# A change to a kernel

A Trainium2 kernel in Tile for eight cores. Each change is traced through the code before it is run; then its result is given, and at the end why.

## The inputs

From the reference program:

~~~python
D_MODEL = 2048
BATCH = 1
SEQ = 512
DEPTH = 1
D_MIX = D_MODEL
D_LRU = D_MIX // 2
D_RWKV = D_MIX - D_LRU
LRU_HEADS = 4
LRU_HEAD_DIM = D_LRU // LRU_HEADS
CONV_WIDTH = 4
LRU_C = 8.0
RWKV_HEAD_DIM = 64
RWKV_HEADS = D_RWKV // RWKV_HEAD_DIM
W_LORA = 64
A_LORA = 64
G_LORA = 160
RWKV_PROJ_W = 3 * D_RWKV + W_LORA + A_LORA + G_LORA
IN_W = 2 * D_LRU + RWKV_PROJ_W
D_FF = -(-8 * D_MODEL // (3 * 256)) * 256
N_MOD = 6
RMS_EPS = 1e-6
GN_EPS = 64e-5
L2_EPS = 1e-12
kernel_name = "hybrid_rglru_rwkv7_adaln_layer"
_IN_SPLITS = [D_LRU, 2 * D_LRU]
_RWKV_SPLITS = [int(s) for s in np.cumsum([D_RWKV, D_RWKV, D_RWKV, W_LORA, A_LORA])]
_first_inputs = setup_float32
~~~

The reference program's inputs, by name, type and shape, before any split over the cores:

~~~text
x: bfloat16 [1, 512, 2048]
c: bfloat16 [1, 2048]
w_ada: bfloat16 [1, 2048, 12288]
b_ada: bfloat16 [1, 12288]
norm_mix_g: bfloat16 [1, 2048]
w_in: bfloat16 [1, 2048, 5408]
conv_w: bfloat16 [1, 4, 1024]
conv_b: bfloat16 [1, 1024]
lru_wa: bfloat16 [1, 4, 256, 256]
lru_ba: bfloat16 [1, 1024]
lru_wx: bfloat16 [1, 4, 256, 256]
lru_bx: bfloat16 [1, 1024]
lru_lambda: bfloat16 [1, 1024]
rwkv_mu: bfloat16 [1, 3360]
rwkv_w0: bfloat16 [1, 1024]
rwkv_w2: bfloat16 [1, 64, 1024]
rwkv_a0: bfloat16 [1, 1024]
rwkv_a2: bfloat16 [1, 64, 1024]
rwkv_g2: bfloat16 [1, 160, 1024]
rwkv_k_k: bfloat16 [1, 1024]
rwkv_k_a: bfloat16 [1, 1024]
rwkv_r_k: bfloat16 [1, 16, 64]
rwkv_ln_g: bfloat16 [1, 1024]
rwkv_ln_b: bfloat16 [1, 1024]
w_out: bfloat16 [1, 2048, 2048]
norm_ffn_g: bfloat16 [1, 2048]
w_gu: bfloat16 [1, 2048, 11264]
w_down: bfloat16 [1, 5632, 2048]
final_norm_g: bfloat16 [2048]
~~~

## The kernel

This version passes the check below. Parts that the changes do not touch are left out, as marked.

~~~python
import concourse.bass as bass
from concourse import mybir
BF = mybir.dt.bfloat16
F32 = mybir.dt.float32
ACT = mybir.ActivationFunctionType
OP = mybir.AluOpType
AX = mybir.AxisListType
R8 = ("core_a", "core_b", "hbm")
GRP = [list(range(8))]
P = 128
T = 512
EXPM = -0.6065306597126334
K = 1024
def input_shard_spec():
    row = (None, R8)
    return {
        "norm_mix_g": row, "norm_ffn_g": row, "final_norm_g": (R8,),
        "conv_b": row, "lru_ba": row, "lru_bx": row, "lru_lambda": row,
        "rwkv_w0": row, "rwkv_a0": row, "rwkv_k_k": row, "rwkv_k_a": row,
        "rwkv_ln_g": row, "rwkv_ln_b": row,
        "conv_w": (None, None, R8), "rwkv_r_k": (None, R8, None),
        "rwkv_w2": (None, None, R8), "rwkv_a2": (None, None, R8), "rwkv_g2": (None, None, R8),
# ... lines 23 to 25 left out
    }
def bc(ap, shape):
    return ap.broadcast_to(shape)
def kernel(tc, ins, outs):
    nc = tc.nc
    v, s, g, pe, sy = nc.vector, nc.scalar, nc.gpsimd, nc.tensor, nc.sync
    ds = bass.ds
    with (
        tc.sbuf_pool(name="big", bufs=1) as big,
        tc.sbuf_pool(name="cst", bufs=1) as cst,
        tc.psum_pool(name="ps", bufs=1) as psp,
    ):
        EN = mybir.EngineType
        ms = tc.manual_schedule(engines={EN.Activation, EN.SP, EN.Pool})
        ms.__enter__()
        cnt = [0]
        def B(i, shape=None, dt=F32):
            cnt[0] += 1
            return psp.tile(shape or [P, 512], dt, name=f"b{i}_{cnt[0]}", offset=i * 2 * K)
        def L(shape, dt, name, off):
            return big.tile(shape, dt, name=name, offset=int(off * K))
# ... lines 47 to 54 left out
        wk = L([P, 16, P], BF, "wk", 73.5)
        wr = L([P, 16, P], BF, "wr", 77.5)
        wv = L([P, 16, P], BF, "wv", 81.5)
        wlru = L([P, 16, P], BF, "wlru", 85.5)
        wgt = L([P, 16, P], BF, "wgt", 89.5)
        ya = L([P, 8, T], BF, "ya", 94)
        yb = L([P, 8, T], BF, "yb", 102)
# ... lines 62 to 64 left out
        idf = cst.tile([P, P], F32, name="idf")
        idb = cst.tile([P, P], BF, name="idb")
        nidb = cst.tile([P, P], BF, name="nidb")
        bdb = cst.tile([P, P], BF, name="bdb")
        cent = cst.tile([P, P], BF, name="cent")
        bd64 = cst.tile([P, P], BF, name="bd64")
        onb = cst.tile([P, P], BF, name="onb")
        onf = cst.tile([P, P], F32, name="onf")
        mk2 = cst.tile([P, 2, P], BF, name="mk2")
        mkn = cst.tile([P, P], BF, name="mkn")
        v.memset(onf[:], 1.0)
        v.memset(onb[:], 1.0)
        g.affine_select(out=idf[:], in_=onf[:], pattern=[[1, P]], compare_op=OP.is_equal, fill=0.0, base=0, channel_multiplier=-1)
        for i, cmp in enumerate((OP.is_gt, OP.is_ge)):
            g.affine_select(out=mk2[:, i], in_=onb[:], pattern=[[1, P]], compare_op=cmp, fill=0.0, base=0, channel_multiplier=-1)
        g.affine_select(out=mkn[:], in_=onb[:], pattern=[[-1, P]], compare_op=OP.is_gt, fill=0.0, base=0, channel_multiplier=1)
        pid = nc.partition_id()
        DEP = mybir.DependencyInfo(mybir.DependencyClass.Sync, mybir.DependencyReason.DATA)
        iname = lambda i: getattr(i, "ins", i).name
        raw = lambda i: getattr(i, "ins", i)
        lds = []
        def ld(dst, src, after=(), depth=3):
            i = sy.dma_start(out=dst, in_=src)
            for a_ in after:
                tc.add_manual_dep(raw(i), iname(a_), DEP, reason="order")
            if len(lds) >= depth:
                tc.add_manual_dep(raw(i), iname(lds[-depth]), DEP, reason="throttle")
            lds.append(i)
            return i
        def ldt(dst, src, **kw):
            return sy.dma_start(out=dst, in_=src)
        tokt = cst.tile([1, 16], F32, name="tokt")
        ntok = [0]
        def token():
            i = g.memset(tokt[:, ntok[0]:ntok[0] + 1], 0.0)
            ntok[0] += 1
            return i
        cT = cst.tile([P, 16], BF, name="cT")
        sy.dma_start(out=cT[:], in_=ins["c"][0].rearrange("(p k) -> p k", k=16))
        nrow = cst.tile([4, P], BF, name="nrow")
# ... lines 105 to 110 left out
        brow = cst.tile([6, 256], BF, name="brow")
        sy.dma_start(out=brow[:], in_=ins["b_ada"][0].rearrange("(m c) -> m c", m=6)[:, ds(pid * 256, 256)])
        xin = ins["x"][0].rearrange("(a p) f -> p a f", p=P)
        row2 = cst.tile([14, P], BF, name="row2")
# ... lines 115 to 121 left out
        win = ins["w_in"][0].rearrange("(k p) c -> p k c", p=P)
        def wload(w_, o_, after=(), n=2):
            e_ = 16 // n
            for q in range(n):
                ld(w_[:, q * e_:(q + 1) * e_], win[:, q * e_:(q + 1) * e_, ds(pid * P + o_, P)], after)
        w2p = cst.tile([P, P], BF, name="w2p")
        a2p = cst.tile([P, P], BF, name="a2p")
        g2a = cst.tile([P, P], BF, name="g2a")
        g2b = cst.tile([P, P], BF, name="g2b")
        row3 = cst.tile([7, P], BF, name="row3")
        wa_ = cst.tile([P, 2, P], BF, name="wa_")
        wx_ = cst.tile([P, 2, P], BF, name="wx_")
        xown = cst.tile([P, 4, 256], BF, name="xown")
        fgb = cst.tile([P, 256], BF, name="fgb")
        gfb = cst.tile([P, 256], BF, name="gfb_b")
# ... lines 137 to 146 left out
        mAK = cst.tile([P, 2, 64], BF, name="mAK")
        mAB = cst.tile([P, 2, 64], BF, name="mAB")
        mPN = cst.tile([P, 64], BF, name="mPN")
        id2 = cst.tile([P, 64], BF, name="id2")
# ... lines 151 to 157 left out
        gne = cst.tile([P, 1], F32, name="gne")
        rme = cst.tile([P, 1], F32, name="rme")
        v.memset(gne[:], 64e-5)
        v.memset(rme[:], 1e-6)
        nhf = cst.tile([P, 1], F32, name="nhf")
        v.memset(nhf[:], -0.5)
        gsa = cst.tile([P, 8, 2, 2], F32, name="gsa")
        shfa = cst.tile([P, 8, 2], BF, name="shfa")
        lo_s = cst.tile([P, 3, 64], BF, name="lo_s")
# ... lines 167 to 169 left out
        def bcast(cx, dst, src, pat, sm):
            inc = cx.remote_dma_broadcast_einops(dst, src, remote_sem=sm, repeat=pat)
            cx.wait_inc(sm, inc, acquire=[dst])
        cs = cst.tile([P, 16], BF, name="cs")
        s.activation(cs[:], cT[:], ACT.Silu)
        s.preload_act_table_set("sigmoid_and_others")
        ssq = cst.tile([64, 2], F32, name="ssq")
        rsx = cst.tile([64, 1], F32, name="rsx")
# ... lines 178 to 193 left out
        col1 = cst.tile([P, 16], F32, name="col1")
# ... lines 195 to 203 left out
        mod4 = cst.tile([P, 2, 2], F32, name="mod4")
        v.tensor_tensor(mod4[:], pa[:, 0:4].rearrange("p (m t) -> p m t", m=2), bada[:, 0:2], OP.add)
        gs = cst.tile([P, 2, 2], F32, name="gs")
# ... lines 207 to 219 left out
        for k in range(16):
            G_ = gsa[:, k // 2, 0, k % 2:k % 2 + 1]
            S_ = gsa[:, k // 2, 1, k % 2:k % 2 + 1]
# ... lines 223 to 225 left out
            else:
                s.activation(o_, xnA[:, :, k], ACT.Identity, bias=S_, scale=G_)
        wa2 = L([P, 16, 4, 256], BF, "wa2", 0)
        rec_cm = tc.sbuf_pool(name="rec", bufs=1)
        rec = rec_cm.__enter__()
        def h1(n):
            return rec.tile([P, T], BF, tag="h1", bufs=10, name=n)
        def R_(shape, dt, n):
            return rec.tile(shape, dt, name=n)
        def l2(n):
            return rec.tile([P, T], F32, tag="l2", bufs=5, name=n)
        prf = cst.tile([P, 24], F32, name="prf")
        pr2 = B(6)
        pe.matmul(pr2[:, 0:14], lhsT=row2[:], rhs=idb[0:14, 0:14], start=True, stop=True)
        v.tensor_copy(prf[:, 0:14], pr2[:, 0:14])
        omu = cst.tile([P, 6], F32, name="omu")
        v.tensor_scalar(omu[:], prf[:, 0:6], -1.0, 1.0, OP.mult, OP.add)
        ka1 = cst.tile([P, 1], F32, name="ka1")
        v.tensor_scalar(ka1[:], prf[:, 7:8], -1.0, 1.0, OP.mult, OP.add)
        def pc(i):
            return prf[:, i:i + 1]
        MU, KK, KA, W0, A0, CW, CB, BA, BX, LAM, LNG, LNB, RKP = 0, 6, 7, 8, 9, 10, 14, 15, 16, 17, 18, 19, 20
        def proj(w_, p_, ks):
            for k in ks:
                pe.matmul(p_[:], lhsT=w_[:, k], rhs=hT[:, k, 2:514], start=k == 0, stop=k == 15)
        def mix(src, i, out, tmp):
            s.activation(tmp[:], src[:], ACT.Identity, scale=omu[:, i:i + 1])
            v.tensor_copy(out[:, 0:1], tmp[:, 0:1])
            v.scalar_tensor_tensor(out[:, 1:T], src[:, 0:T - 1], pc(MU + i), tmp[:, 1:T], OP.mult, OP.add)
        mixA = L([P, T], F32, "mixA", 35)
        mixB = L([P, T], F32, "mixB", 37)
        rn = L([P, T], F32, "rn", 39)
        sw = L([P, T], F32, "sw", 41)
# ... lines 259 to 261 left out
        v.memset(cm[:].rearrange("p (c t) -> p c t", t=64)[:, :, 0:1], 0.0)
        E3p = R_([P, 8, 66], BF, "E3p")
        v.memset(E3p[:, :, 0:1], 1.0)
        v.tensor_copy(hown[:], hT[:, :, ds(pid * 64 + 1, 65)])
        plo = B(0)
# ... lines 267 to 271 left out
        lm2 = L([P, 3, 64], F32, "lm2", 38)
        v.tensor_tensor(lm[:], plo3[:, :, 1:65], bc(omu[:, 3:6].unsqueeze(2), [P, 3, 64]), OP.mult)
        v.tensor_tensor(lm2[:], plo3[:, :, 0:64], bc(prf[:, 3:6].unsqueeze(2), [P, 3, 64]), OP.mult)
        v.tensor_tensor(lm[:], lm[:], lm2[:], OP.add)
        s.activation(lo_s[0:64, 0], lm[0:64, 0], ACT.Tanh)
        s.activation(lo_s[:, 1:3], lm[:, 1:3], ACT.Sigmoid)
        v.tensor_copy(lo_s[64:128, 0], lm[64:128, 0])
        bcast(cc, lo_all[:], lo_s[:], "R p a t -> S p a R t", sem[1])
        t1k = token()
        pk = B(1)
        proj(wk, pk, range(16))
        for q in range(2):
            ld(wv[:, 8 * q:8 * q + 8], win[:, 8 * q:8 * q + 8, ds(pid * P + 4096, P)], (t1k,) if q else ())
        ldt(g2a[:], ins["rwkv_g2"][0][0:128], depth=4)
        ldt(g2b[96:128], ins["rwkv_g2"][0][128:160], depth=5)
        wload(wlru, 0)
        for i, n in enumerate(("conv_b", "lru_ba", "lru_bx", "lru_lambda")):
            ldt(row3[i:i + 1], ins[n][0:1], depth=4 + i)
        ldt(row3[4:5], ins["rwkv_ln_g"][0:1], depth=4)
        ldt(row3[5:6], ins["rwkv_ln_b"][0:1], depth=4)
        ldt(row3[6:7], ins["rwkv_r_k"][0].rearrange("h k -> (h k)").unsqueeze(0), depth=4)
        wload(wr, 2048)
        wload(wgt, 1024)
        ldt(wa_[:], ins["lru_wa"][0, 0].rearrange("(k p) c -> p k c", p=P), depth=4)
        ldt(wx_[:], ins["lru_wx"][0, 0].rearrange("(k p) c -> p k c", p=P), depth=4)
        km = h1("km")
        mix(pk, 1, km, mixA)
        kkr = L([P, T], BF, "kkr", 46)
        v.tensor_scalar(kkr[:], km[:], pc(KK), None, OP.mult)
        sq = L([P, T], BF, "sq", 47)
        v.tensor_tensor(sq[:], kkr[:], kkr[:], OP.mult)
        lo_f = [lo_all[:, i].rearrange("p r t -> p (r t)") for i in range(3)]
        pw, pav = B(2), B(3)
        pe.matmul(pw[:], lhsT=w2p[:], rhs=lo_f[0], start=True, stop=True)
        pe.matmul(pav[:], lhsT=a2p[:], rhs=lo_f[0], start=True, stop=True)
        s.activation(sw[:], pw[:], ACT.Sigmoid, bias=pc(W0))
        av = h1("av")
        s.activation(av[:], pav[:], ACT.Sigmoid, bias=pc(A0))
        s.preload_act_table_set("natural_log_exp_and_others")
        v.tensor_tensor_scan(Gp[:], cm[:], sw[:], 0.0, OP.mult, OP.add)
        psq = B(5)
        pe.matmul(psq[:], lhsT=bdb[:], rhs=sq[:], start=True, stop=True)
        v.tensor_scalar(rn[:], psq[:], 1e-24, None, OP.max)
        s.activation(rn[:], rn[:], ACT.Ln)
        s.activation(rn[:], rn[:], ACT.Exp, scale=-0.5)
        E2 = h1("E2")
        s.activation(E3p[:, :, 1:65], Gp[:].rearrange("p (c t) -> p c t", t=64), ACT.Exp, scale=EXPM)
        s.activation(E2[:], Gp[:], ACT.Exp, scale=-EXPM)
        eG = R_([P, 8], F32, "eG")
        s.activation(eG[:], Gp[:].rearrange("p (c t) -> p c t", t=64)[:, :, 63], ACT.Exp, scale=EXPM)
        c8 = lambda t_: t_[:].rearrange("p (c t) -> p c t", t=64)
        al = h1("al")
        v.tensor_tensor(al[:], kkr[:], rn[:], OP.mult)
        ar = R_([P, 2, 8, 64], BF, "ar")
        bh = h1("bh")
        v.tensor_tensor(bh[:], al[:], av[:], OP.mult)
        v.tensor_tensor(ar[:, 0], c8(al), E3p[:, :, 0:64], OP.mult)
        v.tensor_tensor(bh[:], bh[:], E2[:], OP.mult)
        kp = h1("kp")
        kh = h1("kh")
        g.tensor_scalar(kp[:], av[:], pc(KA), ka1[:], OP.mult, OP.add)
        g.tensor_tensor(kp[:], kp[:], km[:], OP.mult)
        v.tensor_tensor(kh[:], kp[:], E2[:], OP.mult)
        def low(n):
            return tc.high_priority(offset=-n)
        vm = R_([P, T], BF, "vm")
        pv = B(4)
        proj(wv, pv, range(16))
        mix(pv, 2, vm, mixA)
        pg = B(6)
        gT = R_([P, T], BF, "gT")
        with low(100):
            pe.matmul(pg[:], lhsT=g2a[:], rhs=lo_f[1], start=True, stop=False)
            pe.matmul(pg[:], lhsT=g2b[:], rhs=lo_f[2], start=False, stop=True)
        s.copy(gT[:], pg[:])
        AB1 = R_([P, 2, 4, 64], BF, "AB1")
        AK = R_([P, 2, 2, 4, 64], BF, "AK")
        def rot(n):
            return rec.tile([P, 2, 4, 64], BF, tag=n, bufs=2, name=n)
        def tsl(c):
            return slice(c * 64, c * 64 + 64)
        hsl = [slice(0, 64), slice(64, 128)]
        m4 = lambda m_: bc(m_.unsqueeze(1).unsqueeze(1), [P, 2, 4, 64])
        pp4 = lambda p_, w: p_[:, :, w * 256:w * 256 + 256].rearrange("p h (j t) -> p h j t", j=4)
        pPP = B(2, [P, 2, 512])
        PN, PT0 = rot("PN"), R_([P, 2, 4, 64], BF, "PT0")
        def pair(dst, w, lf, rf):
            for j in range(4):
                for a in range(2):
                    c = 2 * j + a
                    for h in range(2):
                        pe.matmul(dst[hsl[a], h, w * 256 + j * 64:w * 256 + j * 64 + 64], lhsT=lf(h, c), rhs=rf(h, c), start=True, stop=True)
        f_al = lambda h, c: ar[hsl[h], 0, c]
        f_rr = lambda h, c: ar[hsl[h], 1, c]
        f_bh = lambda h, c: bh[hsl[h], tsl(c)]
        f_kh = lambda h, c: kh[hsl[h], tsl(c)]
        pair(pPP, 0, f_al, f_bh)
        pair(pPP, 1, f_bh, f_al)
        v.tensor_tensor(PN[:], pp4(pPP, 0), m4(mPN[:]), OP.mult)
        v.tensor_tensor(PT0[:], pp4(pPP, 1), m4(mAB[:, 0]), OP.mult)
        TTb = rot("TTb")
        v.tensor_tensor(TTb[:], PT0[:], m4(id2[:]), OP.add)
        pAK0 = B(0, [P, 2, 512])
        pair(pAK0, 0, f_kh, f_al)
        plru, pr3, pgt, pr = B(7), B(5), B(5), B(6)
        with low(100):
            pe.matmul(pr3[:, 0:7], lhsT=row3[:], rhs=idb[0:7, 0:7], start=True, stop=True)
            v.tensor_copy(prf[:, 14:21], pr3[:, 0:7])
            hb = cst.tile([P, 2], F32, name="hb")
            v.tensor_scalar(hb[:], prf[:, 15:17], 0.5, None, OP.mult)
        with low(200):
            proj(wlru, plru, range(16))
        with low(350):
            proj(wr, pr, range(16))
        with low(500):
            proj(wgt, pgt, range(16))
        uf = l2("uf")
        ub = h1("ub")
        rk, rm, gl = h1("rk"), h1("rm"), R_([P, T], BF, "gl")
        rkb = cst.tile([P, P], BF, name="rkb")
        g.tensor_scalar(rkb[:], bdb[:], pc(RKP), None, OP.mult)
        g.tensor_scalar(gl[:], gT[:], pc(LNG), 0.0, OP.mult, OP.add)
        def conv():
            v.tensor_scalar(uf[:], plru[:], pc(CW + 3), pc(CB), OP.mult, OP.add)
            for k in range(3):
                d = 3 - k
                v.scalar_tensor_tensor(uf[:, d:T], plru[:, 0:T - d], pc(CW + k), uf[:, d:T], OP.mult, OP.add)
        vt = R_([P, 4, P], BF, "vt")
        btok = R_([P, 4, P], BF, "btok")
        ktok = R_([P, 4, P], BF, "ktok")
        RA = R_([P, 4, 2, 2, 64], BF, "RA")
        pTT = B(2, [P, 512])
        pe.matmul(pTT[:], lhsT=idb[:], rhs=TTb[:].rearrange("p h j t -> p (h j t)"), start=True, stop=True, skip_group_check=True)
        PT = PT0
        for st in range(1, 6):
            pPn = B(4)
            pPt = B(3) if st < 5 else None
            for h in range(2):
                for j in range(4):
# ... lines 411 to 413 left out
            if pPt is not None:
                for h in range(2):
                    for j in range(4):
                        o_ = slice((h * 4 + j) * 64, (h * 4 + j) * 64 + 64)
                        for a in range(2):
                            pe.matmul(pPt[hsl[a], o_], lhsT=PN[hsl[a], h, j], rhs=PT[hsl[a], h, j], start=True, stop=True)
            nPN = rot("PN")
            v.tensor_copy(nPN[:].rearrange("p h j t -> p (h j t)"), pPn[:])
            PN = nPN
            if pPt is not None:
                nPT = rot("PT")
                s.copy(nPT[:].rearrange("p h j t -> p (h j t)"), pPt[:])
                PT = nPT
            for h in range(2):
                for j in range(4):
                    o_ = slice((h * 4 + j) * 64, (h * 4 + j) * 64 + 64)
                    for a in range(2):
                        pe.matmul(pTT[hsl[a], o_], lhsT=PN[hsl[a], h, j], rhs=TTb[hsl[a], h, j], start=False, stop=True,
                                  skip_group_check=True)
            TTb = rot("TTb")
            s.copy(TTb[:].rearrange("p h j t -> p (h j t)"), pTT[:])
            if st == 1:
                v.tensor_tensor(AK[:, 0], pp4(pAK0, 0), m4(mAK[:, 0]), OP.mult)
                pbt = B(0)
# ... lines 438 to 441 left out
                for j in range(4):
                    pe.matmul(pbt[:, j * P:(j + 1) * P], lhsT=ar[:, 0, 2 * j:2 * j + 2].rearrange("p c t -> p (c t)"), rhs=idb[:],
                              start=True, stop=True)
                v.tensor_copy(RA[:, :, :, 0], pbt[:].rearrange("p (j h x) -> p j h x", j=4, h=2))
            if st == 2:
# ... lines 447 to 450 left out
                lt = cst.tile([P, 8], F32, name="lt")
# ... lines 452 to 469 left out
                tu_ = token()
            if st == 3:
                pbt = B(0)
                for j in range(4):
                    pe.matmul(pbt[:, j * P:(j + 1) * P], lhsT=kh[:, j * P:(j + 1) * P], rhs=idb[:], start=True, stop=True)
                s.copy(ktok[:].rearrange("p j x -> p (j x)"), pbt[:])
                pak = B(1)
                for j in range(4):
                    for h in range(2):
                        o_ = slice((j * 2 + h) * 64, (j * 2 + h) * 64 + 64)
                        for a in range(2):
                            pe.matmul(pak[hsl[a], o_], lhsT=AK[hsl[a], 0, h, j], rhs=vt[hsl[a], j, h * 64:h * 64 + 64], start=True, stop=True)
                v.tensor_copy(RA[:, :, :, 1], pak[:].rearrange("p (j h x) -> p j h x", j=4, h=2))
            if st == 4:
                mix(pr, 0, rm, mixB)
                v.tensor_tensor(ar[:, 1], c8(rm), E3p[:, :, 1:65], OP.mult)
                g.tensor_tensor(rk[:], rm[:], kp[:], OP.mult)
                cc.wait_inc(sem[2], uinc, acquire=[u_all[:]])
                s.preload_act_table_set("gelu_apprx_tanh_and_others")
        wo_in = ins["w_out"][0].rearrange("(k p) c -> p k c", p=P)
        ld(wout[:, 0:8], wo_in[:, 0:8], (tu_,))
        for m in range(3):
            for q in range(2):
                ld(wa2[:, 8 * q:8 * q + 8, m], wada[:, 8 * q:8 * q + 8, 2 + m, ds(pid * 256, 256)])
        ld(xown[:], xin[:, :, ds(pid * 256, 256)])
        ld(wout[:, 8:16], wo_in[:, 8:16])
        ldt(fgb[:], ins["final_norm_g"].rearrange("(o f) -> o f", o=1).broadcast_to([P, 256]), depth=4)
        ldt(gfb[:], ins["b_ada"][0:1, ds(pid * 256 + 5 * 2048, 256)].broadcast_to([P, 256]), depth=4)
        pX = B(3, [P, 4, 2, 128])
        Xb = R_([P, 4, 2, 2, 64], BF, "Xb")
        for j in range(4):
            for h in range(2):
                for a in range(2):
                    pe.matmul(pX[hsl[a], j, h], lhsT=TTb[hsl[a], h, j], rhs=RA[hsl[a], j, h].rearrange("p w x -> p (w x)"),
                              start=True, stop=True)
        for gi in range(2):
            (s.copy if gi == 0 else v.tensor_copy)(
                Xb[:, 2 * gi:2 * gi + 2].rearrange("p j h w x -> p j h (w x)"), pX[:, 2 * gi:2 * gi + 2])
        pP1 = B(6, [P, 2, 512])
        pair(pP1, 0, f_bh, f_rr)
        pair(pP1, 1, f_kh, f_rr)
        pMN = B(0, [P, 2, 2, 4, 64])
        MT = R_([P, 4, 2, 64], BF, "MT")
        ND = R_([P, 4, 2, 64], F32, "ND")
        RT = R_([P, 4, 2, 64], BF, "RT")
        for j in range(4):
            for h in range(2):
                for a in range(2):
                    W_, XV = Xb[hsl[a], j, h, 0], Xb[hsl[a], j, h, 1]
                    bk, kk_ = btok[hsl[a], j, hsl[h]], ktok[hsl[a], j, hsl[h]]
                    vv = vt[hsl[a], j, hsl[h]]
                    pe.matmul(pMN[hsl[h], a, 0, j], lhsT=W_, rhs=bk, start=True, stop=True)
                    pe.matmul(pMN[hsl[h], a, 1, j], lhsT=bk, rhs=XV, start=True, stop=False)
                    pe.matmul(pMN[hsl[h], a, 1, j], lhsT=kk_, rhs=vv, start=False, stop=True)
        e4 = eG[:].rearrange("p (j a) -> p a j", a=2)
        ja = lambda t_: t_[:].rearrange("p j a x -> p a j x")
        s.copy(ja(MT), pMN[:, :, 0])
        v.tensor_tensor(ja(ND), pMN[:, :, 1], bc(e4.unsqueeze(3), [P, 2, 4, 64]), OP.mult)
        NDc = ND[:].rearrange("p j a x -> p (j a) x")
        MTc = MT[:].rearrange("p j a x -> p (j a) x")
        RTc = RT[:].rearrange("p j a x -> p (j a) x")
        Sb = rec.tile([P, 64], BF, tag="Sb", bufs=8, name="Sb")
        v.tensor_copy(Sb[:], NDc[:, 0])
        DD = cst.tile([P, 8], F32, name="DD")
        v.tensor_tensor(DD[:, 0:7], eG[:, 0:7], eG[:, 1:8], OP.mult)
        def ft(n):
            return rec.tile([P, 64], F32, tag=n, bufs=2, name=n)
        qD = ft("qD")
        v.scalar_tensor_tensor(qD[:], NDc[:, 0], eG[:, 1:2], NDc[:, 1], OP.mult, OP.add)
        Sbs = [None, Sb]
        for c in range(1, 7):
            pS = B(2 + c % 2)
            for h in range(2):
                pe.matmul(pS[hsl[h], 0:64], lhsT=MTc[hsl[h], c], rhs=Sb[hsl[h]], start=True, stop=True)
            Sb = rec.tile([P, 64], BF, tag="Sb", bufs=8, name="Sb")
            Sbs.append(Sb)
            if c < 6:
                ee = ft("ee")
                v.scalar_tensor_tensor(ee[:], qD[:], eG[:, c + 1:c + 2], NDc[:, c + 1], OP.mult, OP.add)
            v.scalar_tensor_tensor(Sb[:], pS[:, 0:64], eG[:, c:c + 1], qD[:], OP.mult, OP.add)
            if c < 6:
                qD = ft("qD")
                v.scalar_tensor_tensor(qD[:], pS[:, 0:64], DD[:, c:c + 1], ee[:], OP.mult, OP.add)
            if c == 1:
                v.tensor_tensor(AB1[:], pp4(pP1, 0), m4(mAB[:, 1]), OP.mult)
                pRT = B(0, [P, 2, 512])
                for j in range(4):
                    for h in range(2):
                        for a in range(2):
                            pe.matmul(pRT[hsl[h], a, j * 64:j * 64 + 64], lhsT=Xb[hsl[a], j, h, 0], rhs=AB1[hsl[a], h, j], start=True, stop=True)
                v.tensor_tensor(ja(RT), pRT[:, :, 0:256].rearrange("p a (j t) -> p a j t", j=4),
                                ar[:, 1].rearrange("p (j a) t -> p a j t", a=2), OP.add)
                v.tensor_tensor(AK[:, 1], pp4(pP1, 1), m4(mAK[:, 1]), OP.mult)
        ysq = h1("ysq")
        rs = R_([P, T], F32, "rs")
        t1 = R_([P, T], F32, "t1")
        ybo = R_([P, T], BF, "ybo")
        bvg = R_([P, T], F32, "bvg")
        pY = B(6, [P, 2, 512])
        def ylocal():
            for j in range(4):
                js = slice(j * 64, j * 64 + 64)
                for h in range(2):
                    for a in range(2):
                        pe.matmul(pY[hsl[h], a, js], lhsT=vt[hsl[a], j, hsl[h]], rhs=AK[hsl[a], 1, h, j],
                                  start=j == 0, stop=False, skip_group_check=True)
                        pe.matmul(pY[hsl[h], a, js], lhsT=Xb[hsl[a], j, h, 1], rhs=AB1[hsl[a], h, j],
                                  start=False, stop=False, skip_group_check=True)
            fence.append(v.tensor_copy(fsc[:], pY[:, 1, 255:256]))
        fence = []
        fsc = cst.tile([P, 1], F32, name="fsc")
        def ystate(cs_):
            for c in cs_:
                a, j = c % 2, c // 2
                for h in range(2):
                    i_ = pe.matmul(pY[hsl[h], a, j * 64:j * 64 + 64], lhsT=Sbs[c][hsl[h]], rhs=RTc[hsl[h], c], start=False,
                                   stop=True, skip_group_check=True)
                    tc.add_manual_dep(raw(i_), iname(fence[0]), DEP, reason="row tiles share a bank")
        def gn(hf):
            hs = slice(hf * 256, hf * 256 + 256)
            yv = pY[:, :, hf * 128:hf * 128 + 128].rearrange("p a (j t) -> p j a t", t=64)
            r4 = lambda t_: t_[:, hs].rearrange("p (j a t) -> p j a t", a=2, t=64)
            s.activation(r4(ysq), yv, ACT.Square)
            pvr = B(1 - hf)
            pe.matmul(pvr[:, 0:256], lhsT=bd64[:], rhs=ysq[:, hs], start=True, stop=True)
            v.tensor_tensor(r4(t1), yv, r4(gl), OP.mult)
            s.activation(rs[:, hs], pvr[:, 0:256], ACT.Ln, bias=gne[:])
            s.activation(rs[:, hs], rs[:, hs], ACT.Exp, scale=-0.5)
            v.tensor_tensor(t1[:, hs], t1[:, hs], rs[:, hs], OP.mult)
            v.tensor_tensor(ybo[:, hs], t1[:, hs], bvg[:, hs], OP.add)
# ... lines 600 to 605 left out
        rg, ig, aa, m2 = l2("rg"), l2("ig"), l2("aa"), l2("m2")
        s.activation(rg[:], pgr[:], ACT.Tanh, bias=hb[:, 0:1], scale=0.5)
        s.activation(ge[:], pgt[:], ACT.Gelu_apprx_tanh)
        for k in range(2):
            pe.matmul(pgi[:], lhsT=wx_[:, k], rhs=up[:, k], start=k == 0, stop=k == 1)
        s.activation(ig[:], pgi[:], ACT.Tanh, bias=hb[:, 1:2], scale=0.5)
        s.preload_act_table_set("natural_log_exp_and_others")
        s.activation(m2[:], rg[:], ACT.Exp, scale=lt[:, 7:8], bias=lt[:, 7:8])
# ... lines 614 to 618 left out
        s.activation(m2[:], m2[:], ACT.Exp, scale=0.5)
        with low(100):
            pbo = B(0)
            pe.matmul(pbo[:], lhsT=rkb[:], rhs=rk[:], start=True, stop=True)
            v.tensor_tensor(bvg[:], pbo[:], vm[:], OP.mult)
            v.scalar_tensor_tensor(bvg[:], bvg[:], pc(LNB), gT[:], OP.add, OP.mult)
# ... lines 625 to 633 left out
        def send(dst, src, sm):
            sends.append((sm, cc.remote_dma_broadcast_einops(dst, src, remote_sem=sm, repeat="R p t -> S p R t"), dst))
# ... lines 636 to 644 left out
        mod6 = cst.tile([P, 3, 2], F32, name="mod6")
        v.tensor_tensor(mod6[:], pm[:, 0:6].rearrange("p (m t) -> p m t", m=3), bada[:, 2:5], OP.add)
        shf = cst.tile([P, 2], BF, name="shf")
        v.tensor_copy(shf[:], mod6[:, 1])
        Gf = cst.tile([P, 2], F32, name="Gf")
# ... lines 650 to 659 left out
        def gload(dst, o_, n):
            for q in range(2):
                src = guin[:, 8 * q:8 * q + 8, ds(pid * 704 + o_, n)]
                ld(dst[:, 8 * q:8 * q + 8], src if n <= P else src.rearrange("p k (m c) -> p k m c", c=P))
        UP = 5632
# ... lines 665 to 671 left out
        gload(wguB[:, :, 6], 512, P)
        ld(wa2[:, :, 3], wada[:, :, 5, ds(pid * 256, 256)])
        def gw(m, k):
            return wguA[:, k, m] if m < 4 else wguB[:, k, m - 4]
# ... lines 676 to 680 left out
        ssg = cst.tile([8, T], F32, name="ssg")
        ssl = cst.tile([1, T], F32, name="ssl")
# ... lines 683 to 686 left out
        for t in range(2):
            for q in range(4):
                pe.transpose(pxo[:, t, q * P:(q + 1) * P], xown[:, q, t * P:(t + 1) * P], idb[:])
        xoT = rec.tile([P, 2, 512], BF, name="xoT")
        s.copy(xoT[:], pxo[:])
        po = [B(4), B(3)]
        for t in range(2):
            for k in range(8):
                pe.matmul(po[t][:], lhsT=wout[:, k, t * P:(t + 1) * P], rhs=ya[:, k], start=k == 0, stop=False, skip_group_check=True)
        v.tensor_copy(z_all[:, :, :, 1], shfa[:])
        toks = []
        for hf in range(2):
            hs = slice(hf * 256, hf * 256 + 256)
            for t in range(2):
                for k in range(8):
                    pe.matmul(po[t][:, hs], lhsT=wout[:, 8 + k, t * P:(t + 1) * P], rhs=yb[:, k, hs], start=False, stop=k == 7,
                              skip_group_check=True)
                v.scalar_tensor_tensor(x2T[:, t, hs], po[t][:, hs], mod6[:, 0, t:t + 1], xoT[:, t, hs], OP.mult, OP.add)
                s.activation(sqz[:, t, hs], x2T[:, t, hs], ACT.Square)
                v.tensor_scalar(zz[:, t, hs], x2T[:, t, hs], Gf[:, t:t + 1], None, OP.mult)
            bcast(cc, z_all[:, :, :, 2 + hf * 256:258 + hf * 256], zz[:, :, hs], "R p t s -> S p R t s", sem[hf])
            toks.append(token())
            pss = B(5)
            for t in range(2):
                pe.matmul(pss[:, 0:256], lhsT=onb[:], rhs=sqz[:, t, hs], start=t == 0, stop=t == 1)
            s.copy(ssl[0:1, hs], pss[0:1, 0:256])
            bcast(cc, ssg[0:8, hs], ssl[0:1, hs], "R p t -> S (R p) t", sem[2 + hf])
        cz.__exit__(None, None, None)
        pgf = B(2)
        for k in range(16):
            pe.matmul(pgf[:, 0:256], lhsT=bc(cs[:, k:k + 1], [P, P]), rhs=wa2[:, k, 3], start=k == 0, stop=k == 15)
        gfc = cst.tile([P, 256], F32, name="gfc")
        v.tensor_tensor(gfc[:], pgf[:, 0:256], gfb[:], OP.add)
        wd = L([P, 8, 5, 256], BF, "wd", 0)
        wdh = L([P, 4, 256], BF, "wdh", 20)
        x2k = L([P, 4, 256], F32, "x2k", 22)
        wdin = ins["w_down"][0].rearrange("(r q) f -> r q f", r=8)
        wdp = wdin.rearrange("(a b) q f -> b q a f", b=2)
        for b in range(2):
# ... lines 726 to 731 left out
        act_all = ffn.tile([P, 8, 5, T], BF, name="act_all")
        act_h = ffn.tile([P, 9, T], BF, name="act_h")
# ... lines 734 to 736 left out
        shb = cst.tile([P, 11], F32, name="shb")
        banks = [(6, 7), (2, 3), (4, 5)]
        bi = [0]
        def ftile(dt, n, bufs=2):
            return ffn.tile([P, 256], dt, tag=n, bufs=bufs, name=n)
        def rstd(h2):
            hs2 = slice(h2 * 256, h2 * 256 + 256)
            prs = B(h2)
            pe.matmul(prs[:, 0:256], lhsT=onf[0:8], rhs=ssg[0:8, hs2], start=True, stop=True)
            s.preload_act_table_set("natural_log_exp_and_others")
            s.activation(rsb[:, hs2], prs[:, 0:256], ACT.Ln, scale=1.0 / 2048, bias=rme[:])
            s.activation(rsb[:, hs2], rsb[:, hs2], ACT.Exp, scale=-0.5)
        def gu(m, hf, bk):
            p_ = B(bk)
            r_ = slice(1, 258) if hf == 0 else slice(258, 514)
            n = 257 if hf == 0 else 256
            for k in range(16):
                pe.matmul(p_[:, 0:n], lhsT=gw(m, k), rhs=z_all[:, k // 2, k % 2, r_], start=k == 0, stop=k == 15)
            if hf == 0:
                s.copy(shb[:, m:m + 1], p_[:, 0:1])
                return p_[:, 1:257]
            return p_[:, 0:256]
        for hf in range(2):
            hs = slice(hf * 256, hf * 256 + 256)
            inc = 0
            for i in range(6):
# ... lines 763 to 765 left out
                if i == 0:
                    pgx = gu(0, hf, bk[0])
                    gp_, up_ = pgx[0:64], pgx[64:128]
                    gb, ub_ = shb[0:64, 0:1], shb[64:128, 0:1]
                    if hf == 0:
                        rstd(0)
                else:
                    mg, mu_ = ((1, 3), (2, 4), (8, 5), (9, 6), (10, 7))[i - 1]
                    pg_, pu_ = gu(mg, hf, bk[0]), gu(mu_, hf, bk[1])
                    gp_, up_ = pg_, pu_
                    gb, ub_ = shb[:, mg:mg + 1], shb[:, mu_:mu_ + 1]
                if hf == 0 and i == 4:
                    rstd(1)
                tg = ftile(F32, "tg")
                v.tensor_tensor(tg[0:n], gp_, rsb[0:n, hs], OP.mult)
                sg = ftile(F32, "sg")
                s.activation(sg[0:n], tg[0:n], ACT.Silu, bias=gb)
                tu = ftile(F32, "tu")
                ac = ftile(BF, "ac", 4)
                if i == 0:
# ... lines 786 to 789 left out
                    for b in range(2):
                        inc += cc.remote_dma_broadcast_einops(act_h[64 * b:64 * b + 64, 1 - b:9 - b, hs], ac[0:64],
                                                              remote_sem=sem[hf], repeat="R p t -> S p R t")
                else:
                    v.tensor_tensor(tu[:], up_, rsb[:, hs], OP.mult)
                    v.scalar_tensor_tensor(ac[:], tu[:], ub_, sg[:], OP.add, OP.mult)
                    inc += cc.remote_dma_broadcast_einops(act_all[:, :, i - 1, hs], ac[:], remote_sem=sem[hf],
                                                          repeat="R p t -> S p R t")
            cc.wait_inc(sem[hf], inc, acquire=[act_all[:, :, :, hs], act_h[:, :, hs]])
        ca.__exit__(None, None, None)
        for t in range(2):
# ... lines 801 to 805 left out
        ots = [L([P, 8, 256], BF, f"ot{q}", 64.5 + 4 * q) for q in range(4)]
        cf = tc.collective(replica_groups=GRP, shared_outs=[x3_all[:]], sems=4)
        cc = cf.__enter__()
        sem = list(cc.sems)
        oin = outs[0][0].rearrange("(q p) f -> p q f", p=P)
        ms.__exit__(None, None, None)
        ms = tc.manual_schedule(engines={EN.Activation, EN.SP, EN.Pool, EN.DVE})
        ms.__enter__()
        s.preload_act_table_set("natural_log_exp_and_others")
        for q in range(4):
            pd = B(2 + q)
            qs = slice(q * P, (q + 1) * P)
            n_ = 0
            for r in range(1, 8, 2):
                pe.matmul(pd[:, 0:256], lhsT=act_h[:, r, qs], rhs=wdh[:, r // 2], start=n_ == 0, stop=False)
                n_ += 1
            for i in range(5):
                for r in range(8):
                    pe.matmul(pd[:, 0:256], lhsT=act_all[:, r, i, qs], rhs=wd[:, r, i], start=False, stop=(i == 4 and r == 7))
            x3 = ffn.tile([P, 256], F32, tag="x3", bufs=2, name="x3")
            v.tensor_tensor(x3[:], pd[:, 0:256], gfc[:], OP.mult)
            v.tensor_tensor(x3[:], x3[:], x2k[:, q], OP.add)
            pay = ffn.tile([P, 129], F32, tag="pay", bufs=2, name="pay")
            jk = ffn.tile([P, 256], BF, tag="jk", bufs=2, name="jk")
# ... lines 830 to 832 left out
            sr = ffn.tile([P, 1], F32, tag="sr", bufs=2, name="sr")
# ... lines 834 to 845 left out
        cf.__exit__(None, None, None)
        ms.__exit__(None, None, None)
        ffn_cm.__exit__(None, None, None)
~~~

## The check

Each version is built for the chip and then run in the instruction-level simulator with its race detector on. The run must end, and the outputs must be finite and agree with the reference within bounds. A version can fail by a data race, a semaphore race, a deadlock, NaN or inf, wrong values, a read of memory that it has not written, or a refusal by the build. The simulator fills memory that was never written with NaN and refuses most reads of bytes that still belong to an earlier tile. Tile gives a tile its slot at its first write; tiles of one tag take their slots in the order in which the code first writes them, while other ready work may be reordered; a deadlock over slots is found when the kernel is built. The race detector takes semaphore waits and drains, with what follows from them, as order. Queue order serves between TensorE's matmuls and transposes, except in the row-tile case below; on another engine it does not order a compute instruction's write after an earlier compute instruction's read, whatever the distance. It also counts as data races, when nothing orders them, two engines on one PSUM bank and 32-partition quadrant, reads included; two matmuls from different row tiles of one tiling mode into one bank and quadrant; and two Pool instructions in which different Q7 cores both read or both write the same 16 partitions, the cores being counted from each operand's start partition. A wait on an engine's compute instruction covers its earlier compute instructions. Most reads of SBUF or PSUM bytes last written under another tensor's name are refused, padding included.

## Change 1, to the kernel above

~~~diff
--- before.py
+++ after.py
@@ -36,7 +36,7 @@
         tc.psum_pool(name="ps", bufs=1) as psp,
     ):
         EN = mybir.EngineType
-        ms = tc.manual_schedule(engines={EN.Activation, EN.SP, EN.Pool})
+        ms = tc.manual_schedule(engines={EN.Activation, EN.SP, EN.Pool, EN.PE})
         ms.__enter__()
         cnt = [0]
         def B(i, shape=None, dt=F32):
@@ -280,6 +280,14 @@
         t1k = token()
         pk = B(1)
         proj(wk, pk, range(16))
+        fq = []
+        def fill(n):
+            for _ in range(n):
+                if fq:
+                    fq.pop(0)()
+        def bg(w_, p_):
+            for k in range(16):
+                fq.append(lambda k=k: proj(w_, p_, (k,)))
         for q in range(2):
             ld(wv[:, 8 * q:8 * q + 8], win[:, 8 * q:8 * q + 8, ds(pid * P + 4096, P)], (t1k,) if q else ())
         ldt(g2a[:], ins["rwkv_g2"][0][0:128], depth=4)
@@ -294,6 +302,8 @@
         wload(wgt, 1024)
         ldt(wa_[:], ins["lru_wa"][0, 0].rearrange("(k p) c -> p k c", p=P), depth=4)
         ldt(wx_[:], ins["lru_wx"][0, 0].rearrange("(k p) c -> p k c", p=P), depth=4)
+        pv = B(4)
+        proj(wv, pv, range(8))
         km = h1("km")
         mix(pk, 1, km, mixA)
         kkr = L([P, T], BF, "kkr", 46)
@@ -302,6 +312,8 @@
         v.tensor_tensor(sq[:], kkr[:], kkr[:], OP.mult)
         lo_f = [lo_all[:, i].rearrange("p r t -> p (r t)") for i in range(3)]
         pw, pav = B(2), B(3)
+        psq = B(5)
+        pe.matmul(psq[:], lhsT=bdb[:], rhs=sq[:], start=True, stop=True)
         pe.matmul(pw[:], lhsT=w2p[:], rhs=lo_f[0], start=True, stop=True)
         pe.matmul(pav[:], lhsT=a2p[:], rhs=lo_f[0], start=True, stop=True)
         s.activation(sw[:], pw[:], ACT.Sigmoid, bias=pc(W0))
@@ -309,8 +321,6 @@
         s.activation(av[:], pav[:], ACT.Sigmoid, bias=pc(A0))
         s.preload_act_table_set("natural_log_exp_and_others")
         v.tensor_tensor_scan(Gp[:], cm[:], sw[:], 0.0, OP.mult, OP.add)
-        psq = B(5)
-        pe.matmul(psq[:], lhsT=bdb[:], rhs=sq[:], start=True, stop=True)
         v.tensor_scalar(rn[:], psq[:], 1e-24, None, OP.max)
         s.activation(rn[:], rn[:], ACT.Ln)
         s.activation(rn[:], rn[:], ACT.Exp, scale=-0.5)
@@ -335,14 +345,12 @@
         def low(n):
             return tc.high_priority(offset=-n)
         vm = R_([P, T], BF, "vm")
-        pv = B(4)
-        proj(wv, pv, range(16))
+        proj(wv, pv, range(8, 16))
         mix(pv, 2, vm, mixA)
         pg = B(6)
         gT = R_([P, T], BF, "gT")
-        with low(100):
-            pe.matmul(pg[:], lhsT=g2a[:], rhs=lo_f[1], start=True, stop=False)
-            pe.matmul(pg[:], lhsT=g2b[:], rhs=lo_f[2], start=False, stop=True)
+        pe.matmul(pg[:], lhsT=g2a[:], rhs=lo_f[1], start=True, stop=False)
+        pe.matmul(pg[:], lhsT=g2b[:], rhs=lo_f[2], start=False, stop=True)
         s.copy(gT[:], pg[:])
         AB1 = R_([P, 2, 4, 64], BF, "AB1")
         AK = R_([P, 2, 2, 4, 64], BF, "AK")
@@ -374,17 +382,13 @@
         pAK0 = B(0, [P, 2, 512])
         pair(pAK0, 0, f_kh, f_al)
         plru, pr3, pgt, pr = B(7), B(5), B(5), B(6)
-        with low(100):
-            pe.matmul(pr3[:, 0:7], lhsT=row3[:], rhs=idb[0:7, 0:7], start=True, stop=True)
-            v.tensor_copy(prf[:, 14:21], pr3[:, 0:7])
-            hb = cst.tile([P, 2], F32, name="hb")
-            v.tensor_scalar(hb[:], prf[:, 15:17], 0.5, None, OP.mult)
-        with low(200):
-            proj(wlru, plru, range(16))
-        with low(350):
-            proj(wr, pr, range(16))
-        with low(500):
-            proj(wgt, pgt, range(16))
+        pe.matmul(pr3[:, 0:7], lhsT=row3[:], rhs=idb[0:7, 0:7], start=True, stop=True)
+        v.tensor_copy(prf[:, 14:21], pr3[:, 0:7])
+        hb = cst.tile([P, 2], F32, name="hb")
+        v.tensor_scalar(hb[:], prf[:, 15:17], 0.5, None, OP.mult)
+        bg(wlru, plru)
+        bg(wr, pr)
+        bg(wgt, pgt)
         uf = l2("uf")
         ub = h1("ub")
         rk, rm, gl = h1("rk"), h1("rm"), R_([P, T], BF, "gl")
@@ -400,6 +404,7 @@
         btok = R_([P, 4, P], BF, "btok")
         ktok = R_([P, 4, P], BF, "ktok")
         RA = R_([P, 4, 2, 2, 64], BF, "RA")
+        fill(6)
         pTT = B(2, [P, 512])
         pe.matmul(pTT[:], lhsT=idb[:], rhs=TTb[:].rearrange("p h j t -> p (h j t)"), start=True, stop=True, skip_group_check=True)
         PT = PT0
@@ -417,6 +422,7 @@
                         o_ = slice((h * 4 + j) * 64, (h * 4 + j) * 64 + 64)
                         for a in range(2):
                             pe.matmul(pPt[hsl[a], o_], lhsT=PN[hsl[a], h, j], rhs=PT[hsl[a], h, j], start=True, stop=True)
+            fill((5, 5, 3, 3, 3)[st - 1])
             nPN = rot("PN")
             v.tensor_copy(nPN[:].rearrange("p h j t -> p (h j t)"), pPn[:])
             PN = nPN
@@ -481,9 +487,6 @@
                             pe.matmul(pak[hsl[a], o_], lhsT=AK[hsl[a], 0, h, j], rhs=vt[hsl[a], j, h * 64:h * 64 + 64], start=True, stop=True)
                 v.tensor_copy(RA[:, :, :, 1], pak[:].rearrange("p (j h x) -> p j h x", j=4, h=2))
             if st == 4:
-                mix(pr, 0, rm, mixB)
-                v.tensor_tensor(ar[:, 1], c8(rm), E3p[:, :, 1:65], OP.mult)
-                g.tensor_tensor(rk[:], rm[:], kp[:], OP.mult)
                 cc.wait_inc(sem[2], uinc, acquire=[u_all[:]])
                 s.preload_act_table_set("gelu_apprx_tanh_and_others")
         wo_in = ins["w_out"][0].rearrange("(k p) c -> p k c", p=P)
@@ -505,9 +508,7 @@
         for gi in range(2):
             (s.copy if gi == 0 else v.tensor_copy)(
                 Xb[:, 2 * gi:2 * gi + 2].rearrange("p j h w x -> p j h (w x)"), pX[:, 2 * gi:2 * gi + 2])
-        pP1 = B(6, [P, 2, 512])
-        pair(pP1, 0, f_bh, f_rr)
-        pair(pP1, 1, f_kh, f_rr)
+        fill(8)
         pMN = B(0, [P, 2, 2, 4, 64])
         MT = R_([P, 4, 2, 64], BF, "MT")
         ND = R_([P, 4, 2, 64], F32, "ND")
@@ -521,10 +522,14 @@
                     pe.matmul(pMN[hsl[h], a, 0, j], lhsT=W_, rhs=bk, start=True, stop=True)
                     pe.matmul(pMN[hsl[h], a, 1, j], lhsT=bk, rhs=XV, start=True, stop=False)
                     pe.matmul(pMN[hsl[h], a, 1, j], lhsT=kk_, rhs=vv, start=False, stop=True)
+        fill(4)
         e4 = eG[:].rearrange("p (j a) -> p a j", a=2)
         ja = lambda t_: t_[:].rearrange("p j a x -> p a j x")
         s.copy(ja(MT), pMN[:, :, 0])
         v.tensor_tensor(ja(ND), pMN[:, :, 1], bc(e4.unsqueeze(3), [P, 2, 4, 64]), OP.mult)
+        mix(pr, 0, rm, mixB)
+        v.tensor_tensor(ar[:, 1], c8(rm), E3p[:, :, 1:65], OP.mult)
+        g.tensor_tensor(rk[:], rm[:], kp[:], OP.mult)
         NDc = ND[:].rearrange("p j a x -> p (j a) x")
         MTc = MT[:].rearrange("p j a x -> p (j a) x")
         RTc = RT[:].rearrange("p j a x -> p (j a) x")
@@ -539,6 +544,8 @@
         Sbs = [None, Sb]
         for c in range(1, 7):
             pS = B(2 + c % 2)
+            if c > 1:
+                fill(2)
             for h in range(2):
                 pe.matmul(pS[hsl[h], 0:64], lhsT=MTc[hsl[h], c], rhs=Sb[hsl[h]], start=True, stop=True)
             Sb = rec.tile([P, 64], BF, tag="Sb", bufs=8, name="Sb")
@@ -550,7 +557,10 @@
             if c < 6:
                 qD = ft("qD")
                 v.scalar_tensor_tensor(qD[:], pS[:, 0:64], DD[:, c:c + 1], ee[:], OP.mult, OP.add)
-            if c == 1:
+            if c == 2:
+                pP1 = B(6, [P, 2, 512])
+                pair(pP1, 0, f_bh, f_rr)
+                pair(pP1, 1, f_kh, f_rr)
                 v.tensor_tensor(AB1[:], pp4(pP1, 0), m4(mAB[:, 1]), OP.mult)
                 pRT = B(0, [P, 2, 512])
                 for j in range(4):
@@ -560,6 +570,7 @@
                 v.tensor_tensor(ja(RT), pRT[:, :, 0:256].rearrange("p a (j t) -> p a j t", j=4),
                                 ar[:, 1].rearrange("p (j a) t -> p a j t", a=2), OP.add)
                 v.tensor_tensor(AK[:, 1], pp4(pP1, 1), m4(mAK[:, 1]), OP.mult)
+        fill(100)
         ysq = h1("ysq")
         rs = R_([P, T], F32, "rs")
         t1 = R_([P, T], F32, "t1")
@@ -712,11 +723,6 @@
             s.copy(ssl[0:1, hs], pss[0:1, 0:256])
             bcast(cc, ssg[0:8, hs], ssl[0:1, hs], "R p t -> S (R p) t", sem[2 + hf])
         cz.__exit__(None, None, None)
-        pgf = B(2)
-        for k in range(16):
-            pe.matmul(pgf[:, 0:256], lhsT=bc(cs[:, k:k + 1], [P, P]), rhs=wa2[:, k, 3], start=k == 0, stop=k == 15)
-        gfc = cst.tile([P, 256], F32, name="gfc")
-        v.tensor_tensor(gfc[:], pgf[:, 0:256], gfb[:], OP.add)
         wd = L([P, 8, 5, 256], BF, "wd", 0)
         wdh = L([P, 4, 256], BF, "wdh", 20)
         x2k = L([P, 4, 256], F32, "x2k", 22)
@@ -776,6 +782,12 @@
                     gb, ub_ = shb[:, mg:mg + 1], shb[:, mu_:mu_ + 1]
                 if hf == 0 and i == 4:
                     rstd(1)
+                if hf == 0 and i == 5:
+                    pgf = B(0)
+                    for k in range(16):
+                        pe.matmul(pgf[:, 0:256], lhsT=bc(cs[:, k:k + 1], [P, P]), rhs=wa2[:, k, 3], start=k == 0, stop=k == 15)
+                    gfc = cst.tile([P, 256], F32, name="gfc")
+                    v.tensor_tensor(gfc[:], pgf[:, 0:256], gfb[:], OP.add)
                 tg = ftile(F32, "tg")
                 v.tensor_tensor(tg[0:n], gp_, rsb[0:n, hs], OP.mult)
                 sg = ftile(F32, "sg")
@@ -809,7 +821,7 @@
         sem = list(cc.sems)
         oin = outs[0][0].rearrange("(q p) f -> p q f", p=P)
         ms.__exit__(None, None, None)
-        ms = tc.manual_schedule(engines={EN.Activation, EN.SP, EN.Pool, EN.DVE})
+        ms = tc.manual_schedule(engines={EN.Activation, EN.SP, EN.Pool, EN.PE, EN.DVE})
         ms.__enter__()
         s.preload_act_table_set("natural_log_exp_and_others")
         for q in range(4):
~~~

### Trace

1. The hunks, in order:
- Hunk 1 adds PE to the manual-schedule set, so TensorE issues in code order.
- Hunk 2 adds `fq`, `fill` and `bg`, a Python list of deferred `proj` calls.
- Hunk 3 opens `pv` (bank 4) early with k 0..7.
- Hunks 4 and 5 move `psq` (bank 5) ahead of `pw` and `pav`.
- Hunk 6 finishes `pv` with k 8..15 and drops `low` around `pg` (bank 6).
- Hunk 7 defers the projections into `plru` (7), `pr` (6) and `pgt` (5).
- Hunks 8 and 9 add `fill(6)` and `fill((5, 5, 3, 3, 3)[st - 1])`.
- Hunk 10 removes the `pr` mix, `ar[:, 1]` and `rk` from st 4.
- Hunks 11 and 12 put `fill(8)` where `pP1` stood, then add `fill(4)` and the mix after ND.
- Hunks 13 to 15 add `fill(2)` for c > 1, move `pP1`, AB1, RT and `AK[:, 1]` to c == 2, and add `fill(100)`.
- Hunks 16 and 17 move `pgf` and `gfc` to hf 0, i 5, in bank 0.
- Hunk 18 adds PE to the last manual set.

2. Does the deferred queue bind the right operands? `bg(w_, p_)` makes a new scope per call, and `lambda k=k` fixes k. The queue holds 16 + 16 + 16 = 48 calls: plru, pr, pgt. Each call keeps `start=k == 0, stop=k == 15`. Pops are 6 before the loop, then 5, 5, 3, 3, 3, giving 11, 16, 19, 22, 25. `fill(8)` gives 33, `fill(4)` 37, c = 2..6 gives 47, and `fill(100)` pops the last. No call is lost.

3. Is each bank finished before a reader is written? plru completes at pop 16, in st 2, before the `if st == 2` block. The call of `conv()` is not printed; only its definition is. The block holding `lt` and `uinc` is partly left out, so the call's place cannot be confirmed. The printed part of st 1 holds AK and RA work and shows no plru reader. pr completes at pop 32, inside `fill(8)`, and `mix(pr, 0, rm, mixB)` follows `fill(4)`. pgt completes at `fill(100)`, before `s.activation(ge[:], pgt[:], ...)`.

4. Do interleaved accumulations damage one another? The Trainium skill's PSUM page says `first_mm` clears the whole bank on the written quadrants. So no other group may start with `first_mm` in a half-built group's bank and quadrants. In the loop the printed tiles use 4, 3, 0, 1 and 2. pgt starts in bank 5 at pop 33; psq and pr3 were read earlier by the `rn` operation and the `prf` copy. Later fills run beside pMN (0, 1) and pS (2 or 3). No printed tile shares a bank with an open group.

5. Can in-order PE stall on a bank whose release lies behind it? pg in 6 follows pr2, whose reader is the `prf` copy. pr in 6 needs `s.copy(gT[:], pg[:])`, which depends only on the pg matmuls. pPn in 4 needs `mix(pv, 2, vm, mixA)`, written after all 16 pv matmuls. pPP in 2, 3 needs the sw and av activations. pX in 3, 4 needs the last pPn copy and the st 4 pPt copy. At c == 2, `pP1 = B(6, [P, 2, 512])` is 4096 bytes, banks 6 and 7. It needs plru's readers and the pr mix, both from earlier code. pRT in 0, 1 needs MT and ND done. Each release comes from earlier code.

6. Does the early `psq` wait on anything later? Its operand is `sq`, made from kkr, km and pk. pk was projected earlier, and no link in that chain reads pw or pav. `bdb` is used in the same role as before. The early pv half reads wv k 0..7, the q = 0 load, which carries no token. No cycle.

7. Can the fills wait for loads that SP has not reached? wlru, wr and wgt are queued before the first fill, in SP order; no printed dependency on them points at later PE work. The wout and wa2 loads now stand before the last pops. If one of those tiles overlaid hT, SP would hold until `fill(100)`. PE needs no later printed load before that, so the wait would end.

8. Does delaying rm, ar and rk leave a stale reader or a slot cycle? `f_rr` reads `ar[:, 1]` first in pP1 at c == 2, after its write. RT's add also comes there. rk is read in pbo, later. On Pool, rk now follows `cc.wait_inc(sem[2], ...)`; the u exchange does not need rk. For tag h1 the visible names are km, av, E2, al, bh, kp, kh, ub, rm and rk, ten in all. ysq is the eleventh and takes a slot whose readers come earlier. mixB at 37 to 39 KiB overlaps lm2 at 38, whose last read was the early `lm` add. The Identity activation follows the gelu preload; the Trainium skill's ScalarE page counts identity-like cheap functions as filler in every set.

9. Do moved row-tiled matmuls collide? In pP1, row tile h writes bank h. In pRT, row tile a writes bank a. In pS, row tile h writes partitions `hsl[h]`, so the quadrants differ. Fills are full-array matmuls into other banks. AB1 and `AK[:, 1]` are both written before `ylocal`, and ystate keeps its manual dependency on `fence[0]`.

10. Is wa2 overwritten before the moved pgf reads it? wa2 spans 16 × 4 × 256 × 2 = 32,768 bytes from 0. wd is 20,480 bytes from 0, wdh starts at 20 KiB, x2k at 22 KiB. All three lie over wa2, and wd is now created before `wa2[:, k, 3]` is read. Tile makes a tile's release depend on all its accessors, and a later tile gets its place at its first write. The late matmuls are accessors of wa2, so the first wd write waits for them. Taken that way, no byte is replaced early.

11. Does that wait close a loop? wd's loads, in lines partly left out, would hold SP until pgf at hf 0, i 5. Before it, PE needs z_all, ssg and the gate weights, whose printed loads precede wd on SP. Suppose broadcasts stalled too: ac has 4 slots, so i = 4 would block, yet `gu` at i = 5 uses the third bank pair, freed by i = 2's readers. PE still reaches pgf. x2k is another overlapping tile; its writer is not printed. A writer on ACT before the FFN loop would block the shb copies, but no printed line shows one.

12. Is bank 0 free for pgf? `rstd(0)` used B(0) at i = 0 and its Ln read it; `rstd(1)` uses bank 1 and the gate banks are 2 to 7. The operands cs, gfb and `wa2[:, :, 3]` were written earlier under those names. gfc is read only in the last loop. VectorE reads one PSUM operand and one SBUF operand, which is legal.

13. Does the last manual set add a cycle? pd uses banks 2 to 5, one per q, and each matmul reads tiles written earlier. Lines after `sr` are partly left out; the printed DVE order follows the PE order.

14. Nothing printed fails. The riskiest access is the late read of `wa2[:, k, 3]` beneath wd; the release after all accessors closes it, with unseen x2k writes as the remaining doubt. The queue counts place every projection before its printed readers. The forecast is a pass.

Verdict before the run: it passes the check (chance of passing: 73 in 100).

### Result

The version passed the check.

## Why change 1 passed

A near version read memory that it had not written, or went out of bounds:

~~~text
concourse.bass_interp.WorkerFailure: Worker process crashed during simulation: 1 (exit code 1), 2 (exit code 1), 3 (exit code 1), 4 (exit code 1), 5 (exit code 1), 6 (exit code 1), 7 (exit code 1), 8 (exit code 1)
Worker 1 raised RuntimeError: Attempt to read data for sbuf tensor wv_115 (id: 16) accessed memory that's uninitialized
(The other workers' errors are in this exception's `raised`, and on stderr.)
~~~

From that version to this one:

~~~diff
--- before.py
+++ after.py
@@ -281,6 +281,4 @@
         pk = B(1)
         proj(wk, pk, range(16))
-        pv = B(4)
-        proj(wv, pv, range(8))
         fq = []
         def fill(n):
@@ -305,4 +303,6 @@
         ldt(wa_[:], ins["lru_wa"][0, 0].rearrange("(k p) c -> p k c", p=P), depth=4)
         ldt(wx_[:], ins["lru_wx"][0, 0].rearrange("(k p) c -> p k c", p=P), depth=4)
+        pv = B(4)
+        proj(wv, pv, range(8))
         km = h1("km")
         mix(pk, 1, km, mixA)
@@ -405,5 +405,5 @@
         ktok = R_([P, 4, P], BF, "ktok")
         RA = R_([P, 4, 2, 2, 64], BF, "RA")
-        fill(4)
+        fill(6)
         pTT = B(2, [P, 512])
         pe.matmul(pTT[:], lhsT=idb[:], rhs=TTb[:].rearrange("p h j t -> p (h j t)"), start=True, stop=True, skip_group_check=True)
@@ -423,5 +423,5 @@
                         for a in range(2):
                             pe.matmul(pPt[hsl[a], o_], lhsT=PN[hsl[a], h, j], rhs=PT[hsl[a], h, j], start=True, stop=True)
-            fill(4)
+            fill((5, 5, 3, 3, 3)[st - 1])
             nPN = rot("PN")
             v.tensor_copy(nPN[:].rearrange("p h j t -> p (h j t)"), pPn[:])
~~~

The most fragile point is the first half of `pv`. The new `proj(wv, pv, range(8))` reads `wv[:, 0:8]`, and the only printed writers of those bytes are the `ld(wv[:, 8 * q:8 * q + 8], ...)` calls in `for q in range(2):`. In this version that loop stands above the projection, so Tile, which derives dependencies from the accesses already traced, finds the q = 0 load as the writer and makes the matmuls wait for it. The second half, `proj(wv, pv, range(8, 16))`, comes later still and finds the q = 1 load the same way.

The near version had `pv = B(4)` and `proj(wv, pv, range(8))` directly after `proj(wk, pk, range(16))`, above both loads. No earlier write of `wv` existed for those reads to depend on, and the message says `wv_115` was read uninitialized. The two lines now stand after the `wx_` load. With PE under manual schedule, that place is also the issue place.

The deciding rule, that a read depends on writes placed before it in the code, follows from Tile's access history; the message shows the failing read. In the kernel before the change, the whole `wv` projection stood below the loads.

On a chip. No chip run of this version is shown, and a pass in the simulator leaves that open.

The trace in hindsight. The forecast was right. Step 6 came nearest to the deciding place: it matched k 0..7 to the q = 0 load and looked for a cycle, but did not say that this load stands above the read in the code, which is what the near version lacked. Step 8 places `cc.wait_inc(sem[2], ...)` on Pool ahead of `rk`, which is wrong: the call only declares the coming count and holds no engine, so later accesses of `u_all` wait for it, and `rk` is not held. The queue counts hold: 48 calls, 25 popped by the end of the loop, then 33, 37 and 47, with the last in `fill(100)`. Steps 3, 7, 10, 11 and 13 leaned partly on left-out lines: the call of `conv()`, the place of `hT`, the `wd` loads, the `x2k` writer and the lines after `sr`. The pass settles those doubts for the simulator, the late `wa2` read among them.

To carry over. When a projection is moved earlier under a manual TensorE schedule, check that the load of each weight slice it reads still stands above it in the code, since a load written below gives the read nothing to wait for.
